# A change to a kernel

A Trainium2 kernel in Tile. Each change is traced through the code before it is run; then its result is given, and at the end why.

## The reference

~~~python
import jax, jax.numpy as jnp
from jax import lax
import numpy as np
D_MODEL = 1024
BATCH = 1
SEQ = 2048
DEPTH = 1
N_META = 16
BLOCK = 128
PAD = BLOCK - N_META
HEAD_DIM = 64
SB_HEADS = 8
SB_WIDTH = SB_HEADS * HEAD_DIM
SWA_Q_HEADS = 16
SWA_KV_HEADS = 2
SWA_GROUP = SWA_Q_HEADS // SWA_KV_HEADS
SWA_WIDTH = SWA_Q_HEADS * HEAD_DIM
SWA_KV_WIDTH = SWA_KV_HEADS * HEAD_DIM
WINDOW = 128
ROPE_THETA = 10000.0
RMS_EPS = 1e-6
SPLITS = (SB_WIDTH, SB_WIDTH, SB_WIDTH, SWA_WIDTH, SWA_KV_WIDTH, SWA_KV_WIDTH, SB_WIDTH, SWA_WIDTH, D_MODEL, D_MODEL)
IN_COLS = sum(SPLITS)
kernel_name = "hybrid_stickbreak_swa_sink_gated"
def rms_norm(x, g):
    xf = x.astype(jnp.float32)
    y = xf * lax.rsqrt(jnp.mean(xf * xf, axis=-1, keepdims=True) + RMS_EPS)
    return (y * g.astype(jnp.float32)).astype(x.dtype)
def rope(x, pos):
    half = HEAD_DIM // 2
    inv = ROPE_THETA ** (-jnp.arange(half, dtype=jnp.float32) / half)
    ang = pos.astype(jnp.float32)[:, None] * inv[None, :]
    cos = jnp.cos(ang)[None, :, None, :]
    sin = jnp.sin(ang)[None, :, None, :]
    x1 = x[..., :half].astype(jnp.float32)
    x2 = x[..., half:].astype(jnp.float32)
    out = jnp.concatenate([x1 * cos - x2 * sin, x2 * cos + x1 * sin], axis=-1)
    return out.astype(x.dtype)
def stick_breaking_attention(q, k, v, valid):
    B, L, H, d = q.shape
    scale = d ** -0.5
    outs = []
    for blk in range(L // BLOCK):
        q0 = blk * BLOCK
        end = q0 + BLOCK
        z = jnp.einsum('bqhd,bkhd->bhqk', q[:, q0:end], k[:, :end],
                       preferred_element_type=jnp.float32) * scale
        t = q0 + jnp.arange(BLOCK)
        s = jnp.arange(end)
        mask = (s[None, :] < t[:, None]) & valid[None, :end]
        log_beta = jax.nn.log_sigmoid(z)
        log_1m = jnp.where(mask, log_beta - z, 0.0)
        rev = lax.cumsum(log_1m, axis=3, reverse=True)
        suffix = jnp.concatenate([rev[..., 1:], jnp.zeros_like(rev[..., :1])], axis=-1)
        w = jnp.where(mask, jnp.exp(log_beta + suffix), 0.0)
        outs.append(jnp.einsum('bhqk,bkhd->bqhd', w.astype(v.dtype), v[:, :end]))
    return jnp.concatenate(outs, axis=1)
def sliding_window_sink_attention(q, k, v, sinks, valid):
    B, L, Hq, d = q.shape
    nb = L // BLOCK
    scale = d ** -0.5
    qb = q.reshape(B, nb, BLOCK, SWA_KV_HEADS, SWA_GROUP, d)
    def band(t):
        tb = t.reshape(B, nb, BLOCK, SWA_KV_HEADS, d)
        prev = jnp.pad(tb[:, :-1], ((0, 0), (1, 0), (0, 0), (0, 0), (0, 0)))
        return jnp.concatenate([prev, tb], axis=2)
    kb, vb = band(k), band(v)
    vblk = valid.reshape(nb, BLOCK)
    kvalid = jnp.concatenate([jnp.pad(vblk[:-1], ((1, 0), (0, 0)), constant_values=False), vblk], axis=1)
    scores = jnp.einsum('bnqhgd,bnkhd->bnhgqk', qb, kb,
                        preferred_element_type=jnp.float32) * scale
    diff = (BLOCK + jnp.arange(BLOCK))[:, None] - jnp.arange(2 * BLOCK)[None, :]
    mask = ((diff >= 0) & (diff < WINDOW))[None] & kvalid[:, None, :]
    scores = jnp.where(mask[None, :, None, None], scores, -jnp.inf)
    sink = sinks.astype(jnp.float32).reshape(SWA_KV_HEADS, SWA_GROUP)[None, None, :, :, None, None]
    sink = jnp.broadcast_to(sink, scores.shape[:-1] + (1,))
    probs = jax.nn.softmax(jnp.concatenate([scores, sink], axis=-1), axis=-1)[..., :-1]
    o = jnp.einsum('bnhgqk,bnkhd->bnqhgd', probs.astype(v.dtype), vb)
    return o.reshape(B, L, Hq * d)
def setup_inputs(seed: int = 0) -> dict:
    key = jax.random.key(seed)
    ks = jax.random.split(key, 10)
    f32 = jnp.float32
    x = jax.random.normal(ks[0], (BATCH, SEQ, D_MODEL), f32)
    meta_tokens = jax.random.normal(ks[1], (N_META, D_MODEL), f32)
    norm_gain = 1.0 + 0.02 * jax.random.normal(ks[2], (DEPTH, D_MODEL), f32)
    w_in = jax.random.normal(ks[3], (DEPTH, D_MODEL, IN_COLS), f32) * D_MODEL ** -0.5
    w_branch_sb = jax.random.normal(ks[4], (DEPTH, SB_WIDTH, D_MODEL), f32) * SB_WIDTH ** -0.5
    w_branch_swa = jax.random.normal(ks[5], (DEPTH, SWA_WIDTH, D_MODEL), f32) * SWA_WIDTH ** -0.5
    w_out = jax.random.normal(ks[6], (DEPTH, D_MODEL, D_MODEL), f32) * D_MODEL ** -0.5
    attn_sinks = jax.random.normal(ks[7], (DEPTH, SWA_Q_HEADS), f32)
    final_norm_gain = 1.0 + 0.02 * jax.random.normal(ks[8], (D_MODEL,), f32)
    return {"x": x, "meta_tokens": meta_tokens, "norm_gain": norm_gain, "w_in": w_in,
            "w_branch_sb": w_branch_sb, "w_branch_swa": w_branch_swa, "w_out": w_out,
            "attn_sinks": attn_sinks, "final_norm_gain": final_norm_gain}
def reference(x, meta_tokens, norm_gain, w_in, w_branch_sb, w_branch_swa, w_out, attn_sinks, final_norm_gain):
    B = x.shape[0]
    meta = jnp.broadcast_to(meta_tokens[None].astype(x.dtype), (B, N_META, D_MODEL))
    pad = jnp.zeros((B, PAD, D_MODEL), x.dtype)
    h = jnp.concatenate([pad, meta, x], axis=1)
    L = h.shape[1]
    idx = jnp.arange(L)
    valid = idx >= PAD
    pos = idx - PAD
    offsets = [int(o) for o in np.cumsum(SPLITS)[:-1]]
    for l in range(DEPTH):
        xn = rms_norm(h, norm_gain[l])
        proj = xn @ w_in[l]
        sb_q, sb_k, sb_v, sw_q, sw_k, sw_v, sb_z, sw_z, g_sb, g_sw = jnp.split(proj, offsets, axis=-1)
        o_sb = stick_breaking_attention(sb_q.reshape(B, L, SB_HEADS, HEAD_DIM),
                                        sb_k.reshape(B, L, SB_HEADS, HEAD_DIM),
                                        sb_v.reshape(B, L, SB_HEADS, HEAD_DIM), valid).reshape(B, L, SB_WIDTH)
        q = rope(sw_q.reshape(B, L, SWA_Q_HEADS, HEAD_DIM), pos)
        k = rope(sw_k.reshape(B, L, SWA_KV_HEADS, HEAD_DIM), pos)
        o_sw = sliding_window_sink_attention(q, k, sw_v.reshape(B, L, SWA_KV_HEADS, HEAD_DIM),
                                             attn_sinks[l], valid)
        y_sb = (o_sb * jax.nn.silu(sb_z)) @ w_branch_sb[l]
        y_sw = (o_sw * jax.nn.silu(sw_z)) @ w_branch_swa[l]
        merged = jax.nn.sigmoid(g_sb) * y_sb + jax.nn.sigmoid(g_sw) * y_sw
        h = h + merged @ w_out[l]
    return rms_norm(h, final_norm_gain)[:, BLOCK:]
_drawn_inputs = setup_inputs
def setup_inputs(seed=0):
    import zlib
    import numpy as np
    out = dict(_drawn_inputs(seed))
    spreads = {}
    factors = {'meta_tokens': 4.942, 'norm_gain': 8.0, 'attn_sinks': 8.0, 'final_norm_gain': 3.0}
    for name, (base, spread) in spreads.items():
        noise = np.random.default_rng([zlib.crc32(name.encode()), seed]).standard_normal(out[name].shape)
        drawn = base * np.exp(spread * noise) if base else spread * noise
        out[name] = __import__('jax').numpy.asarray(drawn.astype(out[name].dtype))
    for name, factor in factors.items():
        out[name] = (out[name] * factor).astype(out[name].dtype)
    return out
~~~

## The kernel

This version passes the check below. Parts that the changes do not touch are left out, as marked.

~~~python
from contextlib import ExitStack
import concourse.bass as bass
import concourse.tile as tile
from concourse import mybir
from concourse._compat import with_exitstack
F32 = mybir.dt.float32
F32R = mybir.dt.float32r
I32 = mybir.dt.int32
AF = mybir.ActivationFunctionType
ALU = mybir.AluOpType
AX = mybir.AxisListType
PSUM = bass.MemoryType.PSUM
DRAM = bass.MemoryType.DRAM
P = 128
D = 1024
KT = D // P
# ... lines 17 to 20 left out
NB = SEQ // P
# ... lines 22 to 30 left out
AB = 6
QW = 6.0
SB = 4
FAST = 16
IDLE = 13
PLAIN = 2
FIRST = (2.0, 3.0)
C_SBQ, C_SBK, C_SBV, C_SWQ, C_SWK, C_SWV, C_SBZ, C_SWZ, C_GSB, C_GSW = (
    0, 512, 1024, 1536, 2560, 2688, 2816, 3328, 4352, 5376)
def f32(ap):
    return ap.bitcast(F32)
@with_exitstack
def tile_kernel(ctx, tc, x, xt, meta, metat, gain, w_in, w_sb, w_sw, w_out, sinks, fgain,
                cost, sint, ident_c, sel_c, out):
    nc = tc.nc
    V, A, G, T = nc.vector, nc.scalar, nc.gpsimd, nc.tensor
    def DMA(dst, src):
        return nc.sync.dma_start(*(t.bitcast(F32) if t.dtype == F32R else t for t in (dst, src)))
    ctx.enter_context(tc.manual_schedule(engines={mybir.EngineType.PE}))
    cp = ctx.enter_context(tc.tile_pool(name="const", bufs=1, side="left"))
    dp = ctx.enter_context(tc.tile_pool(name="dram", bufs=1, space=DRAM))
    pp = ctx.enter_context(tc.tile_pool(name="ps", bufs=1, space=PSUM))
    def ps(tag):
        return pp.tile([P, 512], F32, tag=tag, name="ps_" + tag, bufs={"g": 2, "z": 2, "t": 2, "o": 2}[tag])
# ... lines 55 to 102 left out
    def evac_split(h, l, acc, scale=1.0):
        A.activation(h, acc, AF.Copy, scale=scale)
        V.scalar_tensor_tensor(l, acc, scale, f32(h), op0=ALU.mult, op1=ALU.subtract)
    def rsqrt(r, ssq, pool, mid=lambda: None, t=None):
        V.tensor_scalar(ssq, ssq, 1.0 / D, EPS, op0=ALU.mult, op1=ALU.add)
        A.activation(r, ssq, AF.Ln)
        A.activation(r, r, AF.Exp, scale=-0.5)
# ... lines 110 to 112 left out
        V.tensor_tensor(t, r, r, op=ALU.mult)
        V.tensor_tensor(t, t, ssq, op=ALU.mult)
        V.tensor_scalar(t, t, -0.5, 1.5, op0=ALU.mult, op1=ALU.add)
        V.tensor_tensor(r, r, t, op=ALU.mult)
# ... lines 117 to 139 left out
    def drain(*gens):
        for _ in chain(*gens):
            pass
    wp = ctx.enter_context(tc.tile_pool(name="w", bufs=1, side="right"))
    kept = {}
    put_off, ready = [], {}
    def load(c0, w=w_in):
        raw = wp.tile([P, KT, P], F32, tag="raw", name="raw", bufs=2)[:, :w.shape[2], :]
        DMA(raw, w[c0 // P])
        return raw
    def weights(c0, w=w_in, raw=None, split=split, keep=True):
        if c0 in ready:
            return ready.pop(c0)
        n = w.shape[2]
        wh, wl = (wp.tile([P, KT, P], F32R, tag=t, name=t, bufs=3)[:, :n, :] for t in ("wh", "wl"))
        key = w.name, c0
        if key in kept:
            for t, k in zip((wh, wl), kept[key]):
                DMA(t, k)
            return wh, wl
        raw = load(c0, w) if raw is None else raw
        split(wh, wl, raw)
        if not keep:
            return wh, wl
        kept[key] = [dram(f"{t}_{w.name}_{c0}", [P, n, P], F32R) for t in "hl"]
        for t, k in zip((wh, wl), kept[key]):
            if put_off is None:
                DMA(k, t)
            else:
                put_off.append((k, t))
        return wh, wl
# ... lines 171 to 184 left out
        V.tensor_tensor(a, a, b, op=ALU.mult)
        h, l = ring(), ring()
        A.copy(h, a)
        V.tensor_tensor(l, a, f32(h), op=ALU.subtract)
# ... lines 189 to 194 left out
        V.tensor_tensor(t, h, l, op=ALU.mult)
        h, l = h.bitcast(F32R), l.bitcast(F32R)
        A.copy(h, t)
        V.tensor_tensor(l, t, f32(h), op=ALU.subtract)
# ... lines 199 to 201 left out
        V.tensor_tensor(l, t, f32(h), op=ALU.subtract)
# ... lines 203 to 216 left out
        b11, b21, b12, b22 = (stg() for _ in names)
# ... lines 218 to 223 left out
        t3 = free()
        V.tensor_tensor(t3, b22, b12, op=ALU.subtract)
        V.tensor_tensor(b12, b12, b11, op=ALU.subtract)
        part_split(*blk["t1", k], b12)
        part_split(*blk["b22", k], b22)
        V.tensor_tensor(b22, b22, b12, op=ALU.subtract)
        V.tensor_tensor(b21, b21, b22, op=ALU.subtract)
# ... lines 231 to 239 left out
        w = [wp.tile([P, KT, P], F32R, tag=t, name=t, bufs=3) for t in ("wh", "wl")]
        parts = [[t[:, i * HK:(i + 1) * HK] for t in w] for i in range(2)]
# ... lines 242 to 249 left out
        one, two = raws
# ... lines 251 to 253 left out
        V.tensor_tensor(r, low[0], low[1], op=ALU.add)
        V.tensor_tensor(q, r, one[0], op=ALU.subtract)
        yield
        w = fill(r, q)
        V.tensor_tensor(q, one[1], q, op=ALU.subtract)
        V.tensor_tensor(r, one[0], low[0], op=ALU.subtract)
# ... lines 260 to 263 left out
        V.tensor_tensor(r, low2[0], low2[1], op=ALU.add)
        V.tensor_tensor(q, r, two[0], op=ALU.subtract)
        yield
        w = fill(r, low[1])
        V.tensor_tensor(r, two[1], q, op=ALU.subtract)
        yield w
        w = fill(q, r)
        V.tensor_tensor(q, two[0], low2[0], op=ALU.subtract)
# ... lines 272 to 274 left out
        ga, gb = groups
        n, m = iter(range(14)), iter(range(14))
        def product(acc, w, name, start=False, stop=False):
            wh, wl = w
            for k in range(HK):
                h, l = blk[name, k]
                T.matmul(acc, lhsT=wh[:, k, :], rhs=h, start=start and k == 0, stop=False, skip_group_check=True)
                T.matmul(acc, lhsT=wh[:, k, :], rhs=l, start=False, stop=False, skip_group_check=True)
                T.matmul(acc, lhsT=wl[:, k, :], rhs=h, start=False, stop=stop and k == HK - 1, skip_group_check=True)
# ... lines 284 to 291 left out
        def close(d, z, w):
            gt = gate_of(d, ga)
            product(z, w, "t4", stop=True)
            t = part[d, ga] = new(d, ga)
            V.tensor_tensor(t, z, gt, op=ALU.mult)
# ... lines 297 to 299 left out
        def middle():
            during(next(m))
        rest = lambda: None
# ... lines 303 to 362 left out
    def finish(ringl, blk, away, blocks, ahead, out_sums):
        cp = cst.enter_context(tc.tile_pool(name="wb", bufs=1, side="right"))
        banks = iter(range(1 << 30))
        loaded = [None]
        def bank():
            return ps("gzt"[next(banks) % 3])
# ... lines 369 to 444 left out
            def fetch(key, ring):
                blk[key] = ring(), ring()
                return DMA(f32(blk[key][1]), away[key])
# ... lines 448 to 450 left out
                    u = wp.tile([P, KT, P], F32, tag=tag, name="other", bufs=3).rearrange("p k c -> p (k c)")
# ... lines 452 to 531 left out
            own("s1", osb_tiles)
            fetched("t1", osb_tiles, weight_sums("t1"))
            own("s2", extra)
            def summed(dst, a, b, op, key=None):
                def f():
                    V.tensor_tensor(dst, a, b, op=op)
                    if key:
                        name, k = key
                        A.copy(places[name][k][0], dst)
                return f
            def low_of(name, k, src, copies=None):
                def f():
                    h, l = places[name][k]
                    V.tensor_tensor(l, src, f32(h), op=ALU.subtract)
                    if copies:
                        high(copies, k)
                return f
# ... lines 549 to 552 left out
                def f():
                    h, l = places[name][k]
                    V.tensor_tensor(l, f32(l), f32(h), op=ALU.subtract)
                    if copies:
                        high(copies, k)
# ... lines 558 to 577 left out
                def f():
                    if k == 0:
                        for j in ks:
                            s3_high(j)
                    low_of("s3", k, c21[k], "t3")()
# ... lines 583 to 592 left out
            def product(acc, a, b, t, start=False, stop=False, c=slice(0, GT)):
                ts = slice(t * P, (t + 1) * P)
                for k in range(HK):
                    (ah, al), (bh, bl) = a[k], b[k]
                    T.matmul(acc[:, c], lhsT=ah[:, ts], rhs=bh[:, c], start=start and k == 0, stop=False, skip_group_check=True)
                    T.matmul(acc[:, c], lhsT=ah[:, ts], rhs=bl[:, c], start=False, stop=False, skip_group_check=True)
                    T.matmul(acc[:, c], lhsT=al[:, ts], rhs=bh[:, c], start=False, stop=stop and k == HK - 1, skip_group_check=True)
            def add(g, t, ch, acc):
                r = res[g, t][ch]
                V.tensor_tensor(r, acc, r, op=ALU.add)
                return r
# ... lines 604 to 607 left out
                    pair = cp.tile([P, 2, 2], F32, tag="ssq", name="ssq2", bufs=4)
# ... lines 609 to 613 left out
                q = cp.tile([P, 2], F32, tag="rs", name="rs2", bufs=4)
# ... lines 615 to 678 left out
            u = cp.tile([P, 2], F32, tag="rs", name="rs2", bufs=4)
# ... lines 680 to 712 left out
                    sum_of = cp.tile([P, 2, 2], F32, tag="ssq", name="ssq2", bufs=4)[:, 0, :1]
# ... lines 714 to 719 left out
            q = cp.tile([P, 2], F32, tag="rs", name="rs2", bufs=4)
# ... lines 721 to 737 left out
        for half, groups in enumerate(halves):
# ... lines 739 to 902 left out
                        u = raw_tile() if i < 3 else columns2(wp.tile([P, KT, P], F32, tag="raw", name="raw", bufs=2))
# ... lines 904 to 909 left out
                u = columns2(wp.tile([P, KT, P], F32, tag="raw", name="raw", bufs=2))
# ... lines 911 to 927 left out
                    pair = cp.tile([P, 2, 2], F32, tag="ssq", name="ssq2", bufs=4)
# ... lines 929 to 932 left out
                        rs = cp.tile([P, 2], F32, tag="rs", name="rs2", bufs=4)[:, :len(ts)]
# ... lines 934 to 977 left out
    tp = fst.enter_context(tc.tile_pool(name="tmp", bufs=1, side="right"))
    xh, xl = {}, {}
    for tag, shape, n in (("ssq", [P, 2, 4], 3), ("rs", [P, 4], 2), ("rs8", [P, 8], 1), ("nwt", [P, 4], 2)):
        for _ in range(n):
            tp.tile(shape, F32, tag=tag, name=tag, bufs=n)
    def tmp(dt=F32, rows=P):
        return tp.tile([rows, GT], dt, tag="tmp", name="tmp", bufs=9)
    def ring_x(dt=F32):
        return tp.tile([P, GT], dt, tag="xs", name="xs", bufs=XS)
    def sums():
        return tp.tile([P, 2, 4], F32, tag="ssq", name="ssq", bufs=3)
    def squares(src, rows, n):
        ssq = sums()
# ... lines 991 to 996 left out
    def scales(ssq, rows, n, tag="rs", mid=lambda: None):
        V.tensor_tensor(ssq[:rows, 0, :n], ssq[:rows, 0, :n], ssq[:rows, 1, :n], op=ALU.add)
        rs = tp.tile([P, 4], F32, tag=tag, name="rs", bufs=2)
        rsqrt(rs[:rows, :n], ssq[:rows, 0, :n], tp, mid)
        return rs
    def spread(rs, rows, n):
        acc = ps("t")
        for i in range(n):
            T.transpose(acc[:, i * rows:(i + 1) * rows], rs[:rows, i:i + 1].to_broadcast([rows, P]), ident[:rows, :rows])
        return acc[:, :n * rows]
    def scale_rows(rs, rb=None):
        if rb is None:
            rb = tp.tile([P, GT], F32, tag="rb", name="rb", bufs=1)
        A.copy(rb, spread(rs, P, 4))
        return rb
# ... lines 1012 to 1014 left out
    def normal(g, k, t, rb):
        V.scalar_tensor_tensor(t, t, gn[:, k:k + 1], rb, op0=ALU.mult, op1=ALU.mult)
        A.copy(xh[g][:, k, :], t)
        yield
        V.tensor_tensor(xl[g][:, k, :], t, f32(xh[g][:, k, :]), op=ALU.subtract)
    rbs = {}
# ... lines 1021 to 1030 stand in the diff
        rows = spread(rs, NM, 1)
        V.tensor_tensor(t, t, gn.unsqueeze(2).to_broadcast([P, KT, NM]), op=ALU.mult)
        V.tensor_tensor(t, t, rows.unsqueeze(1).to_broadcast([P, KT, NM]), op=ALU.mult)
        yield
        A.copy(mx[:, :, 0:NM], t)
        V.tensor_tensor(mx[:, :, 32:], t, f32(mx[:, :, 0:NM]), op=ALU.subtract)
    def gemm(acc, w, g, more=False, low_last=False):
        wh, wl = w
        for k in range(KT):
            terms = [(wh, xh[g]), (wh, xl[g]), (wl, xh[g])]
            if low_last:
                terms.append(terms.pop(1))
            for i, (a, b) in enumerate(terms):
                T.matmul(acc, lhsT=a[:, k, :], rhs=b[:, k, :], start=k == i == 0, stop=k == KT - 1 and i == 2)
            if k < KT - 1 or more:
                yield 0.65
    def gemm_meta(pm, w):
        for k in range(KT):
            for t in w:
                T.matmul(pm[:48, :P], lhsT=mx[:, k, :], rhs=t[:, k, :], start=k == 0 and t is w[0],
# ... lines 1051 to 1060 left out
    def col_tile(w, g, use, first=False, bank="g", mbank="o"):
        acc = ps(bank)
        pm = None
        yield from gemm(acc, w, g, first)
        if first:
            pm = ps(mbank)
            gemm_meta(pm, w)
        use(g, acc, None if pm is None else meta_sum(pm))
        yield 0.65
# ... lines 1070 to 1074 left out
        def use(g, acc, ms):
            h, l = tmp(F32R), low(acc)
            evac_split(h, l, acc)
            for i, t in enumerate((h, l)):
                DMA(kd[p][g][i][:, :GT], t)
            if ms is not None:
                def later():
                    mc = meta_cols(sums_back[p] if p < 2 else ms, "t" if p < 2 else "o")
                    h, l = tmp(F32R)[:, :NM], tmp(F32R)[:, :NM]
                    A.copy(h, mc)
                    V.tensor_tensor(l, mc, f32(h), op=ALU.subtract)
                    for i, t in enumerate((h, l)):
                        DMA(kd[p][3][i][:, GT:], t)
                pending.append(later)
        return w(C_SBK + p * P), use, True
    def sb_q(p, w=weights):
        def use(g, acc, ms):
            h, l = tmp(F32R), low(acc)
            evac_split(h, l, acc, 0.125)
            DMA(qd[p][g][0], h)
            DMA(qd[p][g][1], l)
# ... lines 1096 to 1108 left out
        V.tensor_tensor(lv, mv, f32(hv), op=ALU.subtract)
    pending, soon, late = [], [], []
    def flush(queue):
        todo = queue[:]
# ... lines 1113 to 1166 left out
        def use(g, acc, ms):
            e = acc if spare[0] and not silu else tmp()
            A.activation(e, acc, AF.Sigmoid)
            if silu:
                V.tensor_tensor(e, acc, e, op=ALU.mult)
            DMA(dst[g], e)
        return w(c0), use, False
    def tiles_by_tile(makes, groups, meta=False, bank="g"):
# ... lines 1175 to 1182 left out
    def lagged(gen):
        for n, c in enumerate(gen):
            yield c
            if n in (2, 4, 6):
                flush({2: soon, 4: late, 6: pending}[n])
# ... lines 1188 to 1238 left out
            def use(g, acc, ms):
                n = g - groups[0]
                t = tmp()
                rope(acc, ct[:, cols(n)], sn[:, cols(n)], t, tmp(), 1.0)
                then(lambda: put_k(t, n * GT, GT))
                if ms is not None:
                    def later():
                        t, u = (tmp()[:, :NM] for _ in range(2))
                        rope(meta_cols(ms, "t"), cm, sm, t, u, 1.0)
                        put_k(t, 8 * P, NM)
                    pending.append(later)
            return weights(C_SWK), use, True
        def sw_v():
            def use(g, acc, ms):
                n = g - groups[0]
                rows = to_rows(acc, vv[:, 4 * n:4 * n + 4, :, 0:64], vv[:, 4 * n:4 * n + 4, :, 64:128])
                def later():
                    rows()
                    if ms is not None:
                        meta_rows(ms, vv[:NM, 8, :, 0:64], vv[:NM, 8, :, 64:128])
                    if half == 0 and n == 0:
                        DMA(ksv, kk[:, :, 0:P])
                        DMA(vsv, vv[:, 0].rearrange("p a d -> p (a d)"))
                pending.append(later)
# ... lines 1263 to 1265 left out
            def use(g, acc, ms):
                n = g - groups[0]
                t = tmp()
                rope(acc, ct[:, cols(n)], sn[:, cols(n)], t, tmp(), 0.125)
                q = sp.tile([P, 2, GT], F32R, tag="q", name="q", bufs=QB)
                def put_q():
                    for a in range(2):
                        r = slice(64 * a, 64 * a + 64)
                        o = slice(64 - 64 * a, 128 - 64 * a)
                        A.copy(q[r, a, :], t[r])
                        V.tensor_tensor(q[o, a, :], t[r], f32(q[r, a, :]), op=ALU.subtract)
                then(put_q)
                qs[p, g] = q, clock[0] + QW
# ... lines 1279 to 1461 left out
            wh = bp.tile([P, GT], F32R, tag="wh", name="wth", bufs=3)
            wl = bp.tile([P, GT], F32R, tag="wl", name="wtl", bufs=3)
# ... lines 1464 to 1497 left out
        steps = [(h, g, n, j) for h in range(8) for g in reversed(groups) for n in range(4 - g) for j in range(4)]
# ... lines 1499 to 1521 left out
    HK = KT // 2
    def put(hl, k, t):
        A.copy(hl[0][:, k, :], t)
        V.tensor_tensor(hl[1][:, k, :], t, f32(hl[0][:, k, :]), op=ALU.subtract)
    def part(g, k):
        return f32(xh[g][:, k, :]), f32(xl[g][:, k, :])
    def step_back(t, k, g, k1, g1, e):
        (h0, l0), (h1, l1) = part(g, k), part(g1, k1)
        V.tensor_tensor(t, h0, h1, op=ALU.subtract)
        V.tensor_tensor(e, l0, l1, op=ALU.subtract)
        V.tensor_tensor(t, t, e, op=ALU.add)
        return t
# ... lines 1534 to 1536 left out
    def combined(ga, gb, pool, short, firsts, thirds):
        t2, t3, t4 = [tuple(pool.tile([P, HK, GT], F32R, tag=f"{n}{s}", name=f"{n}{s}") for s in "hl")
                      for n in ("t2", "t3", "t4")]
        t1 = (xh[gb], xl[gb])
        def steps():
            rest = lambda: None
            for k, s in enumerate(firsts):
                (h21, l21), (h22, l22) = (part(g, k + HK) for g in (ga, gb))
                u, w = tmp(), tmp()
                V.tensor_tensor(u, h22, s, op=ALU.subtract)
                rest()
                V.tensor_tensor(u, u, l22, op=ALU.add)
                A.copy(t2[0][:, k, :], u)
                V.tensor_tensor(w, h21, u, op=ALU.subtract)
                V.tensor_tensor(w, w, l21, op=ALU.add)
                A.copy(t4[0][:, k, :], w)
                V.tensor_tensor(t2[1][:, k, :], u, f32(t2[0][:, k, :]), op=ALU.subtract)
                def rest(k=k, w=w):
                    V.tensor_tensor(t4[1][:, k, :], w, f32(t4[0][:, k, :]), op=ALU.subtract)
# ... lines 1556 to 1566 stand in the diff
              for n in ("t1", "t2", "t3", "t4")]
        put_by = []
        def steps():
            x_tiles(gb, gb % 2)
            rb = scale_rows(rs, short())
            bs = [short(), short(), *(ring_x() for _ in range(HK)), tmp(), tmp()]
            for k in range(KT):
                DMA(bs[k], xt[gb, k])
            last = iter(())
            for k in range(KT):
                one = normal(gb, k, bs[k], rb)
                next(one)
                drain(last)
                last = one
                if k == HK - 1:
                    yield
            drain(last)
            yield
            lows = []
# ... lines 1586 to 1593 left out
            for k in range(HK):
                (h11, l11), (h21, l21) = part(ga, k), part(ga, k + HK)
                b12, b22 = bs[k], bs[k + HK]
# ... lines 1597 to 1616 left out
    def pair_weights(c, d, pool, out, begin=False):
        raws, whole = [], []
# ... lines 1619 to 1622 left out
        a11, a12, a21, a22 = (r[:, j:j + HK, :] for r in raws for j in (0, HK))
        r1, r2, r3, r4 = (tmp().rearrange("p (k c) -> p k c", k=HK) for _ in range(4))
        s2, s1, s3, s4 = ([pool.tile([P, HK, P], F32R, tag="s" + i, name="s" + i, bufs=SB) for i in "hl"] for _ in range(4))
        V.tensor_tensor(r1, a21, a22, op=ALU.add)
        V.tensor_tensor(r2, r1, a11, op=ALU.subtract)
        if begin:
            A.copy(s2[0], r2)
            A.copy(s1[0], r1)
        V.tensor_tensor(r3, a11, a21, op=ALU.subtract)
        if begin:
            A.copy(s3[0], r3)
            V.tensor_tensor(s2[1], r2, f32(s2[0]), op=ALU.subtract)
            yield
        V.tensor_tensor(r4, a12, r2, op=ALU.subtract)
        if begin:
            A.copy(s4[0], r4)
        for (h, l), r in ((s2, r2), (s1, r1), (s3, r3), (s4, r4)):
            if not begin:
                A.copy(h, r)
            if r is not r2 or not begin:
                V.tensor_tensor(l, r, f32(h), op=ALU.subtract)
# ... lines 1644 to 1669 stand in the diff
            V.tensor_tensor(b21, b21, b22, op=ALU.subtract)
            for name, t in (("t1", b11), ("t2", b22), ("t3", b12), ("t4", b21)):
# ... lines 1672 to 1692 stand in the diff
            return t
        def add(t, acc, u):
            V.tensor_tensor(t, acc, u, op=ALU.add)
        def out_of(use, g, t):
# ... lines 1697 to 1761 stand in the diff
                          for c, dst in ((C_SBZ, zs), (C_SWZ, zw), (C_GSB, gs), (C_GSW, gw)))
    specs = (gsb + gsw[:6] + swz + sbz + gsw[6:], sbz + gsb + gsw)
    def pairs_of(makes):
        made = [mk(lambda c0: c0)[:2] for mk in makes]
        return list(zip(made[::2], made[1::2]))
    halves = ([2, 3], [0, 1])
    g0, g1 = halves[0]
    hand = ExitStack()
    hand.enter_context(tc.manual_schedule(engines={mybir.EngineType.DVE}))
    queue = ExitStack()
    queue.enter_context(tc.manual_schedule(engines={mybir.EngineType.SP}))
    with (tc.tile_pool(name="start", bufs=1, side="left") as bp,
          tc.manual_schedule(engines={mybir.EngineType.Activation})):
        hsplit[0] = vsplit[0] = True
        raws, accs, ms = [], {}, [None] * 3
        def unscaled(g, k, t, fetch=True):
            if fetch:
                DMA(t, xt[g, k])
# ... lines 1780 to 1786 left out
        def square(t, ssq, i, f=0):
            A.activation(t, t, AF.Square, accum_out=ssq[:, f, i:i + 1])
        def products(g, n, tag):
            accs[g, n] = ps(tag)
            drain(gemm(accs[g, n], ts[n][0], ("u", g), low_last=(g, n) == (g0, 0)))
# ... lines 1792 to 1811 left out
            def rest():
                A.copy(wh[:, b], raw[:, b])
                G.tensor_tensor(wl[:, b], raw[:, b], f32(wh[:, b]), op=ALU.subtract)
# ... lines 1815 to 1819 left out
        raw = wp.tile([P, KT, P], F32, tag="raw", name="raw", bufs=2)
        raws.extend(bp.tile([P, GT], F32, tag="raw0", name="raw0", bufs=KT) for k in range(KT))
# ... lines 1822 to 1848 left out
        drain(metas)
        rs = scales(ssq0, P, 4)
# ... lines 1851 to 1858 left out
        todo = blocks(g1)
# ... lines 1860 to 1891 left out
        raw = load(C_SWQ)
        pair = wp.tile([P, KT, P], F32, tag="raw", name="raw", bufs=2).rearrange("p k c -> p (k c)")
# ... lines 1894 to 1916 left out
    for half, groups in enumerate(halves):
        gts = [lambda w=weights, spec=spec: gate(*spec, w) for spec in specs[half]]
        if half == 1:
            with tc.tile_pool(name="fast1", bufs=1, side="left") as bp:
                byhand, hand = ExitStack(), ExitStack()
                byhand.enter_context(tc.manual_schedule(engines={mybir.EngineType.DVE}))
                hand.enter_context(tc.manual_schedule(engines={mybir.EngineType.Activation}))
                vsplit[0] = True
                ts = [mk() for mk in sbt[:3]]
                *sums_x, late_lows, side = combined_anew(*groups, rs1, bp, short)
                pairs = pairs_of([lambda w, spec=spec: gate(*spec, w) for spec in swz])
                nxt = []
                first_pair = pair_weights(pairs[0][0][0], pairs[0][1][0], bp, nxt, True)
                side = chain(mixed(side, first_pair, (6, 7, 9)), first_pair)
                next(side)
                ts.append(gts.pop(0)())
                many = iter((1, 2, 1, 2, 2, 2, 1, 2))
                banks = iter("gzgzgzgz")
                for tiles in (ts[:3], ts[3:]):
                    for g in groups:
                        for w, use, _ in tiles:
                            drain(lagged(col_tile(w, g, use, bank=next(banks))))
# ... lines 1939 to 1950 stand in the diff
            begun = []
            few = 2 if m else 3
            vsplit[0] = True
            sw_k, sw_v, sw_q, attend, ending, sel = window(half, groups, sp)
            if m:
# ... lines 1956 to 1959 left out
                queue.close()
            q = [[lambda p=p: sw_q(p) for p in (2 * s, 2 * s + 1)] for s in range(4)]
            steps = [(s, g) for s in range(4) for g in groups]
            if m:
                (wk, use_k, _), (wv, use_v, _), (wq, use_q, _) = sw_k(), sw_v(), sw_q(0)
                hold[0] = True
                drain(col_tile(wk, g0, use_k), col_tile(wv, g0, use_v), col_tile(wq, g0, use_q, bank="z"))
                flush(waiting)
                drain(lagged(col_tile(wk, g1, use_k, True, "o", "t")))
# ... lines 1969 to 1971 left out
                drain(col_tile(wv, g1, use_v, True, "z", "t"))
                pending.append(lambda: flush(waiting))
                back = tp.tile([P, GT], F32, tag="rb", name="back", bufs=1)
# ... lines 1975 to 1979 left out
                drain(tiles_by_tile(q[0][1:], groups[:1]))
# ... lines 1981 to 1983 left out
            else:
                for mk, gs_ in ((sw_k, groups), (sw_v, groups), *((f, groups[:1]) for f in q[0])):
                    w, use, _ = mk()
                    for g in gs_:
                        drain(lagged(col_tile(w, g, use, bank=("g", "z")[len(begun) % 2])))
                        begun.append(g)
                A.activation(tp.tile([P, 4], F32, tag="nwt", name="nwt", bufs=2)[:, :1], f32(kk_of[0][:, 0, :1]), AF.Exp, scale=0.0)
            drain(tiles_by_tile(sbt[3:4], groups, m, "g" if m else "t"))
# ... lines 1992 to 1996 left out
            drain(side)
            flush_all()
        if half == 0:
            mid = ExitStack()
            tt = mid.enter_context(tc.tile_pool(name="mid", bufs=1, side="left"))
            short = lambda: tt.tile([P, GT], F32, tag="tt", name="tt", bufs=3)
            early = first_sums(*groups, short)
        with tc.tile_pool(name=f"sb{half}", bufs=1, side="left") as bp:
            hsplit[0] = vsplit[0] = False
            side = stick(groups, bp)
            drain(tiles_by_tile(gts[few:few + 1], groups))
            rest = 28 - FAST - PLAIN if half == 0 else 14
            cost_sb = 8 * sum(4 * (4 - g) for g in groups) * 1.31 + 16 * 0.33 + LT[half] * (FIRST[half] - 0.45)
            ratio = cost_sb / ((rest - few - 1) * 10.4)
            weave(tiles_by_tile(gts[few + 1:rest], groups), side, ratio)
            if half == 0:
                hsplit[0] = vsplit[0] = True
                plain = [mk() for mk in gts[rest:rest + 2]]
            drain(side)
        if half == 0:
            with tc.tile_pool(name="fast", bufs=1, side="left") as bp:
# ... lines 2018 to 2044 stand in the diff
            blk, away = {}, {}
            def pieces():
                made = [ringl(F32) for _ in range(43)]
                ring = slots([*(t.bitcast(F32R) for t in made[4:]), wm[0], wm[1], columns(vm[:, 0:2])])
                four = slots([squarish(t) for t in made[:4]])
                low = four(), four()
                its = [outputs_blocks(blk, away, k, *halves[0], ring, ring_x, tmp) for k in range(HK)]
                next(its[0])
                yield
                for k in range(HK):
# ... lines 2055 to 2057 left out
                    if k == 2:
                        for i, t in enumerate(low):
                            DMA(t, w_sw[1][:, i * HK:(i + 1) * HK])
                    if k == 3:
                        raws = [quarters(load(d * P, w_sw)) for d in (0, 2)]
                        blocks.append(weight_blocks(raws, low, four))
# ... lines 2064 to 2073 left out
            byhand = ExitStack()
# ... lines 2075 to 2077 left out
            for mk in (*gts[rest + 1:], None):
                if mk:
                    made_w.append(mk())
                w, use, _ = made_w.pop(0)
                for g in groups:
                    drain(lagged(col_tile(w, g, use)))
# ... lines 2084 to 2129 left out
~~~

## The check

Each version is built for the chip and then run in the instruction-level simulator with its race detector on. The run must end, and the outputs must be finite and agree with the reference within bounds. A version can fail by a data race, a semaphore race, a deadlock, NaN or inf, wrong values, a read of memory that it has not written, or a refusal by the build. The simulator fills memory that was never written with NaN and refuses most reads of bytes that still belong to an earlier tile. Tile gives a tile its slot at its first write; tiles of one tag take their slots in the order in which the code first writes them, while other ready work may be reordered; a deadlock over slots is found when the kernel is built.

## Change 1, to the kernel above

~~~diff
--- before.py
+++ after.py
@@ -1021,10 +1021,22 @@
     def prep(g, rs):
         x_tiles(g, g % 2)
         rb = rbs[g] = scale_rows(rs)
-        for k in range(KT):
-            t = ring_x()
-            DMA(t, xt[g, k])
-            drain(normal(g, k, t, rb))
+        got = []
+        def fetch(k):
+            got.append(ring_x())
+            DMA(got[-1], xt[g, k])
+        for k in range(4):
+            fetch(k)
+        yield
+        for k in range(0, KT, 2):
+            live = [normal(g, j, got[j], rb) for j in (k, k + 1)]
+            for _ in range(2):
+                for one in live:
+                    next(one, None)
+            if k < 4:
+                fetch(k + 4)
+                fetch(k + 5)
+            yield
     def prep_meta(rs):
         t = ring_x()[:, :KT * NM].rearrange("p (k t) -> p k t", k=KT)
         DMA(t, metat.rearrange("(k p) t -> p k t", p=P))
@@ -1556,11 +1568,13 @@
                 yield
             rest()
         def last():
-            more = [step_back(tmp(), k + HK, gb, k, gb, tmp()) for k in range(len(thirds), HK)]
-            for k in range(HK):
-                put(t1, k, firsts[k])
-            for k, t in enumerate(thirds + more):
-                put(t3, k, t)
+            more = []
+            def one_more():
+                more.extend(step_back(tmp(), k + HK, gb, k, gb, tmp()) for k in range(len(thirds), HK))
+            def third(k):
+                put(t3, k, (thirds + more)[k])
+            return [one_more, *(lambda k=k: third(k) for k in range(HK)),
+                    *(lambda k=k: put(t1, k, firsts[k]) for k in range(HK))]
         return t1, t2, t3, t4, steps(), last
     def combined_anew(ga, gb, rs, pool, short):
         ts = [tuple(pool.tile([P, HK, GT], F32R, tag=f"{n}{s}", name=f"{n}{s}") for s in "hl")
@@ -1644,26 +1658,64 @@
         (h1, l1), (h2, l2) = whole
         out.extend([(h1[:, :HK, :], l1[:, :HK, :]), (h1[:, HK:, :], l1[:, HK:, :]), (h2[:, HK:, :], l2[:, HK:, :]),
                     s1, s2, s3, s4])
+    def pair_steps(c, d, pool, out):
+        raws = [load(c), load(d)]
+        a11, a12, a21, a22 = (r[:, j:j + HK, :] for r in raws for j in (0, HK))
+        yield
+        h, l = weights(c, raw=raws[0])
+        out["a11"], out["a12"] = ((h[:, j:j + HK, :], l[:, j:j + HK, :]) for j in (0, HK))
+        yield
+        r1, r2 = (tmp().rearrange("p (k c) -> p k c", k=HK) for _ in range(2))
+        V.tensor_tensor(r1, a21, a22, op=ALU.add)
+        V.tensor_tensor(r2, r1, a11, op=ALU.subtract)
+        yield
+        h, l = weights(d, raw=raws[1])
+        out["a22"] = h[:, HK:, :], l[:, HK:, :]
+        yield
+        def sum_parts(name, r):
+            h, l = out[name] = [pool.tile([P, HK, P], F32R, tag="s" + i, name="s" + i, bufs=SB) for i in "hl"]
+            A.copy(h, r)
+            V.tensor_tensor(l, r, f32(h), op=ALU.subtract)
+        r3, r4 = (tmp().rearrange("p (k c) -> p k c", k=HK) for _ in range(2))
+        V.tensor_tensor(r3, a11, a21, op=ALU.subtract)
+        sum_parts("s2", r2)
+        yield
+        V.tensor_tensor(r4, a12, r2, op=ALU.subtract)
+        sum_parts("s1", r1)
+        yield
+        sum_parts("s3", r3)
+        yield
+        sum_parts("s4", r4)
+        yield
     def sums_ahead(gs_, rs, short):
         ssqs = [sums() for _ in gs_]
         todo = [(g, ssq, i, f) for g, ssq in zip(gs_, ssqs) for i in range(4) for f in range(2)]
-        while todo:
-            for g, ssq, i, f in todo[:4]:
+        got = []
+        def fetch():
+            if todo:
+                g, ssq, i, f = todo.pop(0)
                 t = ring_x()
                 DMA(t, x[g * GT + i * P:g * GT + (i + 1) * P, f * GT:(f + 1) * GT])
-                A.activation(t, t, AF.Square, accum_out=ssq[:, f, i:i + 1])
-            del todo[:4]
+                got.append((t, ssq[:, f, i:i + 1]))
+        for _ in range(3):
+            fetch()
+        while got:
+            t, to = got.pop(0)
+            A.activation(t, t, AF.Square, accum_out=to)
+            fetch()
             yield
         t, u = (short()[:, :8] for _ in range(2))
         for n, ssq in enumerate(ssqs):
             V.tensor_tensor(t[:, 4 * n:4 * n + 4], ssq[:, 0], ssq[:, 1], op=ALU.add)
         rsqrt(rs, t, tp, t=u)
+        yield
     out_sums = {}
     def output_weight_sums():
         for k in range(HK):
             b11, b12, b22, b21 = (ring_x() for _ in range(4))
             for t, (kk, ch) in ((b11, (k, 0)), (b12, (k, 1)), (b22, (k + HK, 1)), (b21, (k + HK, 0))):
                 DMA(t, w_out[0, kk * P:(kk + 1) * P, ch * GT:(ch + 1) * GT])
+            yield
             V.tensor_tensor(b11, b12, b11, op=ALU.subtract)
             V.tensor_tensor(b12, b22, b12, op=ALU.subtract)
             V.tensor_tensor(b22, b22, b11, op=ALU.subtract)
@@ -1672,21 +1724,18 @@
                 out_sums[name, k] = dram(f"o{name}{k}", [P, GT])
                 DMA(out_sums[name, k], t)
             yield
-    def gate_pairs(ga, gb, pairs, pool, sums_x, nxt, ordered, along, between):
+    def gate_pairs(ga, gb, pairs, pool, sums_x, parts, extra):
         t1, t2, t3, t4 = sums_x[:4]
         b11, b21 = ((xh[ga][:, j:j + HK, :], xl[ga][:, j:j + HK, :]) for j in (0, HK))
         b22 = xh[gb][:, HK:, :], xl[gb][:, HK:, :]
-        banks = iter(range(1 << 30))
-        def product(a, b, acc=None, stop=True):
-            start = acc is None
-            if start:
-                acc = ps("gzt"[next(banks) % 3])
-            (wh, wl), (h, l) = a, b
+        now = dict(zip(("a11", "a12", "a22", "s1", "s2", "s3", "s4"), parts))
+        coming = [None, None]
+        def product(acc, name, b, start=False, stop=False):
+            (wh, wl), (h, l) = now[name], b
             for k in range(HK):
                 T.matmul(acc, lhsT=wh[:, k, :], rhs=h[:, k, :], start=start and k == 0, stop=False, skip_group_check=True)
                 T.matmul(acc, lhsT=wh[:, k, :], rhs=l[:, k, :], start=False, stop=False, skip_group_check=True)
                 T.matmul(acc, lhsT=wl[:, k, :], rhs=h[:, k, :], start=False, stop=stop and k == HK - 1, skip_group_check=True)
-            return acc
         def copied(acc):
             t = tmp()
             A.copy(t, acc)
@@ -1697,65 +1746,75 @@
             spare[0] = True
             use(g, t, None)
             spare[0] = False
-        def separate(w, cuse, duse, middle):
-            a11, a12, a22, s1, s2, s3, s4 = w
-            p, u, v, w = (tmp() for _ in range(4))
-            A.copy(p, product(a11, b11))
-            more = product(a12, b21)
-            add(u, product(s2, t2), p)
-            add(p, more, p)
-            middle()
-            out_of(cuse, ga, p)
-            yield
-            p3 = product(s4, b22)
-            p4 = product(a22, t4)
-            p5 = product(s1, t1)
-            add(v, p5, u)
-            add(v, p3, v)
-            out_of(cuse, gb, v)
-            add(u, product(s3, t3), u)
-            add(w, p5, u)
-            out_of(duse, gb, w)
-            add(u, p4, u)
-            out_of(duse, ga, u)
-        def opened(w, cuse, duse):
-            a11, a12, a22, s1, s2, s3, s4 = w
-            one = product(a11, b11, stop=False)
+        def weights_of(n):
+            if n < len(pairs):
+                coming[:] = {}, None
+                coming[1] = pair_steps(pairs[n][0][0], pairs[n][1][0], pool, coming[0])
+                next(coming[1])
+        def prepare(steps=1):
+            for _ in range(steps):
+                if coming[1]:
+                    next(coming[1], None)
+        tail = lambda: None
+        for n, ((_, cuse), (_, duse)) in enumerate(pairs):
+            one, other, two = ps("g"), ps("z"), ps("t")
+            product(one, "a11", b11, True)
+            tail()
+            prepare(2)
+            extra(n, 1)
+            product(other, "a12", b21, True, True)
             p = copied(one)
-            other = product(a12, b21)
-            product(s2, t2, one, False)
-            u = copied(one)
+            weights_of(n + 1)
+            extra(n, 2)
+            product(one, "s2", t2)
             add(p, other, p)
             out_of(cuse, ga, p)
-            yield
-            two = product(s1, t1, stop=False)
-            w = copied(two)
-            product(s3, t3, one, False)
-            v = copied(one)
-            product(s4, b22, two)
-            add(w, w, v)
-            out_of(duse, gb, w)
-            add(u, two, u)
-            out_of(cuse, gb, u)
-            product(a22, t4, one)
-            duse(ga, one, None)
-        for n, ((_, cuse), (_, duse)) in enumerate(pairs):
-            end = n + 1 == len(pairs)
-            this = nxt
-            if n and not end:
-                nxt = []
-                drain(pair_weights(pairs[n + 1][0][0], pairs[n + 1][1][0], pool, nxt))
-            def middle():
-                nonlocal nxt
-                nxt = []
-                ordered()
-                drain(pair_weights(pairs[1][0][0], pairs[1][1][0], pool, nxt))
-            steps = opened(this, cuse, duse) if n else separate(this, cuse, duse, middle)
-            next(steps)
-            next(along, None)
-            if end:
-                between()
-            drain(steps)
+            if n:
+                prepare()
+            extra(n, 3)
+            if n == 0:
+                third = ps("z")
+                product(two, "s4", b22, True, True)
+                u = copied(one)
+                extra(n, 4)
+                product(one, "s3", t3)
+                prepare()
+                extra(n, 5)
+                product(third, "s1", t1, True, True)
+                v = copied(one)
+                prepare(2)
+                extra(n, 6)
+                product(one, "a22", t4, stop=True)
+                add(u, third, u)
+                add(u, two, u)
+                out_of(cuse, gb, u)
+                add(v, third, v)
+                out_of(duse, gb, v)
+                prepare(2)
+                extra(n, 7)
+            else:
+                product(two, "s1", t1, True)
+                u = copied(one)
+                prepare()
+                extra(n, 4)
+                product(one, "s3", t3)
+                w = copied(two)
+                prepare()
+                extra(n, 5)
+                product(two, "s4", b22, stop=True)
+                v = copied(one)
+                add(w, w, v)
+                out_of(duse, gb, w)
+                prepare()
+                extra(n, 6)
+                product(one, "a22", t4, stop=True)
+                add(u, two, u)
+                out_of(cuse, gb, u)
+                prepare()
+                extra(n, 7)
+            tail = lambda use=duse, z=one: use(ga, z, None)
+            now = coming[0]
+        tail()
     sbt = [lambda w=weights, p=p, f=f: f(p, w) for f, p in ((sb_k, 0), (sb_k, 1), (sb_q, 0), (sb_v, 0), (sb_v, 1), (sb_q, 1),
                                               (sb_k, 2), (sb_v, 2), (sb_q, 2), (sb_k, 3), (sb_v, 3), (sb_q, 3))]
     sbz, swz, gsb, gsw = ([(c + p * P, dst[p], dst in (zs, zw)) for p in range(len(dst))]
@@ -1939,12 +1998,19 @@
                             for _ in range(next(many)):
                                 next(side, None)
                 drain(side)
-                def rest():
-                    for h, l, t in late_lows:
-                        V.tensor_tensor(l, t, f32(h), op=ALU.subtract)
-                    byhand.close()
+                def low_of(h, l, t):
+                    V.tensor_tensor(l, t, f32(h), op=ALU.subtract)
+                lows = [lambda a=a: low_of(*a) for a in late_lows]
+                more = output_weight_sums()
+                def extra(n, slot):
+                    if n == 0 and slot in (1, 2):
+                        for f in lows[2 * slot - 2:2 * slot]:
+                            f()
+                    if slot in (2, 4):
+                        next(more, None)
+                gate_pairs(*groups, pairs, bp, sums_x, nxt, extra)
                 hand.close()
-                gate_pairs(*groups, pairs, bp, sums_x, nxt, rest, output_weight_sums(), lambda: None)
+                byhand.close()
             mid.close()
         with tc.tile_pool(name=f"swa{half}", bufs=1, side="left") as sp:
             m = half == 0
@@ -2018,27 +2084,37 @@
                 pairs = pairs_of(gts[-FAST:])
                 sums_x = combined(*groups, bp, short, *early)
                 byhand = ExitStack()
-                byhand.enter_context(tc.manual_schedule(engines={mybir.EngineType.DVE}))
-                with tc.manual_schedule(engines={mybir.EngineType.Activation}):
-                    for n in range(PLAIN):
-                        w, use, _ = plain[n]
-                        for g in groups:
-                            next(sums_x[4])
-                            if n + 1 == PLAIN and g == groups[1]:
-                                drain(first_pair)
-                            drain(lagged(col_tile(w, g, use)))
-                        if n + 2 < PLAIN:
-                            plain.append(gts[rest + n + 2]())
-                        elif n + 2 == PLAIN:
-                            nxt = []
-                            first_pair = pair_weights(pairs[0][0][0], pairs[0][1][0], bp, nxt, True)
-                            next(first_pair)
-                    drain(sums_x[4])
-                    sums_x[5]()
+                byhand.enter_context(tc.manual_schedule(engines={mybir.EngineType.Activation, mybir.EngineType.DVE}))
+                for n in range(PLAIN):
+                    w, use, _ = plain[n]
+                    for g in groups:
+                        next(sums_x[4])
+                        if n + 1 == PLAIN and g == groups[1]:
+                            drain(first_pair)
+                        drain(lagged(col_tile(w, g, use)))
+                    if n + 2 < PLAIN:
+                        plain.append(gts[rest + n + 2]())
+                    elif n + 2 == PLAIN:
+                        nxt = []
+                        first_pair = pair_weights(pairs[0][0][0], pairs[0][1][0], bp, nxt, True)
+                        next(first_pair)
+                drain(sums_x[4])
                 rs = tp.tile([P, 8], F32, tag="rs8", name="rs", bufs=1)
                 rs0, rs1 = rs[:, :4], rs[:, 4:]
-                gate_pairs(*groups, pairs, bp, sums_x, nxt, byhand.close, sums_ahead(halves[1], rs, short),
-                           lambda: prep(halves[1][0], rs0))
+                last_sums = sums_x[5]()
+                squares_of = sums_ahead(halves[1], rs, short)
+                first_x = prep(halves[1][0], rs0)
+                def extra(n, slot):
+                    if n == 0 and slot < 5:
+                        for _ in range((3, 2, 2, 2)[slot - 1]):
+                            last_sums.pop(0)()
+                    if 0 < n < 6 and slot in (2, 4, 5, 7):
+                        next(squares_of, None)
+                    if n + 1 == len(pairs) and slot > 2:
+                        next(first_x, None)
+                gate_pairs(*groups, pairs, bp, sums_x, nxt, extra)
+                drain(first_x)
+                byhand.close()
                 hsplit[0] = False
         else:
             ringl = rings()
~~~

### Trace

1. Hunks in diff order.
 - `prep` becomes a generator: ring `xs` fetches run four ahead, then two `normal` generators at a time. It touches `xh/xl[g]`, tag `rb`, and a `t` bank through `spread`.
 - `last()` returns a list of closures that write `t3`, then `t1`.
 - `pair_steps` is new: tags `raw` (2), `wh`/`wl` (3), `tmp` (9), `sh`/`sl` (SB=4).
 - `sums_ahead` yields per square with three loads ahead. `output_weight_sums` gains a yield.
 - `gate_pairs` is rewritten: banks `g`, `z`, `t`, callbacks `extra(n, slot)`.
 - Both callers supply new `extra` functions and move the closing of the manual-order contexts.

2. Does `last()` finish before its readers? The list holds 1 + 4 + 4 = 9 closures with HK=4. In half 0, `(3, 2, 2, 2)[slot - 1]` pops 9 over slots 1 to 4 of pair 0: slot 1 gives `one_more` and thirds 0 and 1; slot 2 thirds 2 and 3; slots 3 and 4 the four `t1` puts. `product(one, "s3", t3)` follows slot 4 and `product(third, "s1", t1, True, True)` follows slot 5. Both operands are written first.

3. `t1` is `(xh[gb], xl[gb])`, so could a put destroy something still needed? `put(t1, k, ...)` writes k = 0..3 only. `one_more` reads `part(gb, k)` in slot 1, ahead of the first put in slot 3. `b22` is `xh[gb][:, HK:, :]`, blocks 4..7. The plain `col_tile` matmuls on `xh[gb]` precede `gate_pairs`, and Tile tracks that write-after-read.

4. Does each pair's weight generator complete? `pair_steps` yields 8 times: loads, weights c, r1/r2, weights d, r3+s2, r4+s1, s3, s4. `weights_of` takes the first.
 - Pair 0 then calls `prepare()`, `prepare(2)`, `prepare(2)`: five, reaching s1.
 - Pair 1 opens with `product(one, "a11", b11, True)`, which needs only a11; then `prepare(2)` writes s3 and s4 before `weights_of(2)` replaces `coming`.
 - A middle pair has five single `prepare()` calls after `weights_of`, then two at the head of the next.
 - In the last pair `coming[1]` is exhausted and `next(coming[1], None)` does nothing.

 `now = coming[0]` is the same dictionary that is filled later, so the late s3 and s4 appear in it. The key order for pair 0 matches `out.extend`: a11, a12, a22, s1, s2, s3, s4.

5. Can these tiles deadlock over slots?
 - `sh`/`sl`, 4 buffers: the next s2 is written after the slot-5 products (n≥1: after `product(two, "s4", ...)`, so s2, s1, s3 and s4 are all issued). In pair 0 the next s2 and s1 come in the final `prepare(2)`, after all four.
 - `wh`, 3 slots: c_n, d_n, c_{n+1}; d_{n+1} takes c_n's slot, whose last reads, a11 and a12, precede it.
 - `raw`, 2 slots: pair n's raws are last read for r3 and r4 during pair n−1 (r4 reads a12), and new loads come in pair n.
 - `tmp`, 9: around slot 6, u and r1..r4 are held, plus a w or gate tile waiting on its store; the stores depend only on earlier instructions, so a slot returns.

6. PSUM banks: two each of g, z and t.
 - `one` of pair n is read by `tail` after pair n+1's a11 product, which holds the other g bank. Pair n+2 needs pair n's bank after its tail has been issued.
 - In pair 0, `other` and `third` hold the two z banks. Pair 1's `other` takes the first, released by `add(p, other, p)`.
 - At n = 7 `spread` asks for a t bank in slot 3, before `two` is first written; earlier t tiles have all their readers behind them.

 None of these needs a release that lies ahead in the manual order.

7. Are the sums the same? For n ≥ 1: `one` = a11·b11, copied to p; after s2·t2, p plus a12·b21 goes to cuse/ga. u copies a11·b11+s2·t2; s3·t3 is then added and copied as v; w (s1·t1) + v goes to duse/gb; u plus `two` (s1·t1 + s4·b22) goes to cuse/gb; `one` plus a22·t4 goes to duse/ga. This equals the removed `opened`. In pair 0, u+third+two and v+third match the removed v and w. The start flag is set once per bank use: only the first product has `start`, and later ones accumulate, as the Trainium skill's PSUM page describes for a group (`first_mm` first, the rest without). Mid-group reads by the Scalar engine are ordered by Tile; the page allows a synchronised one.

8. The tail's use: in `gate_pairs` `spare[0]` is False outside `out_of`, so `use(ga, z, None)` takes a `tmp` and does not overwrite PSUM. The lambda binds `use=duse, z=one`, so the later loop assignment cannot change it. Each VectorE instruction here has at most one PSUM input.

9. `sums_ahead`: 2 groups × 4 × 2 = 16 squares and a final yield, 17 calls needed. `0 < n < 6` with slots 2, 4, 5, 7 gives 20. The `rsqrt` therefore runs at n = 5, before `first_x` reads `rs0` at n = 7 (8 pairs from FAST = 16). Loads stay three ahead; each popped tile is squared, then replaced.

10. Does `prep` overwrite data in use? `x_tiles(g, g % 2)` with g = 0 suggests that it reuses xh[2], which is `xh[ga]`. `b11` and `b21` are read by the a11 and a12 products, both issued before slot 3 of n = 7, where `first_x` starts; later products read t2..t4, `t1` and `b22`, from the pool and `xh[gb]`. Its five yields take slots 3 to 7, and `drain(first_x)` ends it. Each `normal` gets two `next` calls, so high and low are written. `fetch(k + 4)` comes after tiles k and k+1 are finished, so four `xs` slots suffice. As a generator it would do nothing for a plain caller; no printed line has one besides the changed site.

11. Half 1: `swz` makes 4 pairs (C_SWZ to C_GSB is 1024 columns). `output_weight_sums` has 8 yields, and slots 2 and 4 of four pairs give 8 calls; the last call runs k = 3's stores before its yield. `lows[0:2]` and `lows[2:4]` cover four entries before any t product, s2·t2 included. The lines filling `late_lows` are left out; one per k would be four. The contexts close as `hand` then `byhand`, inner first.

12. Weighing: every count traced closes, and no printed line leads to an unwritten read or a cycle. The riskiest access is `prep` writing the x tiles of group 0 while pair 7 still runs; `if n + 1 == len(pairs) and slot > 2` closes it. Remaining doubt sits on the unseen length of `late_lows` and unseen callers of `prep`. The forecast is a pass.

Verdict before the run: it passes the check (chance of passing: 80 in 100).

### Result

The version passed the check.

## Why change 1 passed

A near version gave wrong values:

~~~text
output 0 (1, 2048, 1024): relative error 1.825e-01 (under 2e-2 is asked for); farthest at (0, 1293, 818): -2.967336654663086 for 2.4474823474884033
~~~

From that version to this one:

~~~diff
--- before.py
+++ after.py
@@ -1574,6 +1574,6 @@
             def third(k):
                 put(t3, k, (thirds + more)[k])
-            return [one_more, *(lambda k=k: put(t1, k, firsts[k]) for k in range(HK)),
-                    *(lambda k=k: third(k) for k in range(HK))]
+            return [one_more, *(lambda k=k: third(k) for k in range(HK)),
+                    *(lambda k=k: put(t1, k, firsts[k]) for k in range(HK))]
         return t1, t2, t3, t4, steps(), last
     def combined_anew(ga, gb, rs, pool, short):
@@ -1778,18 +1778,17 @@
                 u = copied(one)
                 extra(n, 4)
-                product(third, "s1", t1, True, True)
+                product(one, "s3", t3)
                 prepare()
                 extra(n, 5)
-                product(one, "s3", t3)
+                product(third, "s1", t1, True, True)
+                v = copied(one)
+                prepare(2)
+                extra(n, 6)
+                product(one, "a22", t4, stop=True)
                 add(u, third, u)
                 add(u, two, u)
                 out_of(cuse, gb, u)
-                prepare(2)
-                extra(n, 6)
-                product(one, "a22", t4, stop=True)
-                v = copied(one)
-                w = tmp()
-                add(w, third, v)
-                out_of(duse, gb, w)
+                add(v, third, v)
+                out_of(duse, gb, v)
                 prepare(2)
                 extra(n, 7)
~~~

The easiest place to break was pair 0 of `gate_pairs`, where bank `one` accumulates four products and is copied between them. The `duse` result for `gb` needs a11·b11 + s2·t2 + s3·t3 + s1·t1 and no a22·t4; the removed `separate` shows this, since `add(w, p5, u)` stands before `add(u, p4, u)`. The new code keeps it with `v = copied(one)` placed before `product(one, "a22", t4, stop=True)`; then `add(v, third, v)` and `out_of(duse, gb, v)` follow. Bank `one` still ends with a22·t4 for the tail, `use(ga, z, None)`.

The near version issued the a22 product first and copied `v` after it, so `out_of(duse, gb, w)` carried an extra a22·t4. That gives finite, wrong gates, in agreement with relative error 1.825e-01. The rule comes from the code's algebra: a copy of an accumulating bank holds every product issued before it.

The message names row 1293. Which group holds that row is not printed. The meta columns written after group 3 (`kd[p][3][i][:, GT:]`) suggest a reversed token order, so likely group 1, the `gb` of half 1. Swapping the `t1` and `t3` closures does not explain the fault: `one_more` is first and all nine run by slot 4 in both versions.

On a chip. No chip run of this version is shown, and a pass in the simulator leaves that open.

The trace in hindsight. The forecast was right. Step 7 decided it: it compared pair 0's `v` and `u` term by term with the removed `separate`, which is the comparison the near version fails. It did not say that the place of `v = copied(one)` ahead of the a22 product carries the result; step 12 named `prep` as the riskiest access instead.

The recount agrees: 9 closures, 8 yields in `pair_steps`, five `prepare` steps after `weights_of` (three calls in pair 0, five in a later pair), 17 calls needed against 20, five yields of `prep`, 8 calls of `more`.

Step 10 rested on a guess about `x_tiles(g, g % 2)` and on unseen callers of `prep`; step 11 on the unseen length of `late_lows`. The pass shows that none of these broke the check.

To carry over. When products and copies of one accumulating PSUM bank are reordered, list for each copy the products issued before it and compare that sum with the output it feeds.
